# A change to a kernel

A Trainium2 kernel in Tile. Each change is traced through the code before it is run; then its result is given, and at the end why.

## The inputs

From the reference program:

~~~python
D_MODEL = 1024
BATCH = 1
SEQ = 256
DEPTH = 1
D_MIX = D_MODEL
ATT_HEADS = 8
HEAD_DIM = 64
D_ATT = ATT_HEADS * HEAD_DIM
D_CONV = D_MIX - D_ATT
DILATED_PATTERNS = ((128, 1), (512, 4), (2048, 16))
ROPE_THETA = 500000.0
ROT_DIM = HEAD_DIM // 4
CONV_WIDTH = 31
N_MEM = 256
XATT_HEADS = 4
XATT_HEAD_DIM = D_MODEL // XATT_HEADS
D_FF = 4 * D_MODEL
D_IN = 3 * D_ATT + 2 * D_CONV
EPS = 1e-6
NEG_INF = -1e30
DEPTH_2 = 2
D_MIX_2 = D_MODEL
DN_HEADS = 6
DN_WIDTH = DN_HEADS * HEAD_DIM
FX_HEADS = 6
FX_WIDTH = FX_HEADS * HEAD_DIM
POOL_GROUPS = 4
POOL_WIDTH = D_MIX_2 - DN_WIDTH - FX_WIDTH
POOL_GROUP_DIM = POOL_WIDTH // POOL_GROUPS
POOL_WINDOWS = (2, 4, 8, 16)
CONV_WIDTH_2 = 4
DN_CHUNK = 64
FX_BLOCK = 128
D_FF_2 = 2816
N_EXPERTS = 8
TOP_K = 2
D_FF_EXPERT = 1536
N_DENSE = (DEPTH_2 + 1) // 2
N_MOE = DEPTH_2 // 2
N_IN = 4 * DN_WIDTH + 2 * DN_HEADS + 3 * FX_WIDTH + FX_HEADS + POOL_WIDTH
F32 = jnp.float32
_drawn_inputs = setup_inputs
def setup_inputs(seed=0):
    out = dict(first_inputs(seed))
    for name, value in second_inputs(seed + 1).items():
        if name != "x":
            out[name + "_2"] = value
    return out
def setup_inputs(seed=0):
    import zlib
    import numpy as np
    out = dict(_drawn_inputs(seed))
    spreads = {}
    factors = {'norm_mix_g': 3.899,
     'conv_ln_g': 3.298,
     'conv_ln_b': 3.757,
     'norm_x_g': 8.0,
     'norm_mem_g': 8.0,
     'dn_onorm_2': 2.81,
     'fx_qnorm_2': 4.902,
     'fx_knorm_2': 7.517,
     'norm_mlp_g': 3.104}
    for name, (base, spread) in spreads.items():
        noise = np.random.default_rng([zlib.crc32(name.encode()), seed]).standard_normal(out[name].shape)
        drawn = base * np.exp(spread * noise) if base else spread * noise
        out[name] = __import__('jax').numpy.asarray(drawn.astype(out[name].dtype))
    for name, factor in factors.items():
        out[name] = (out[name] * factor).astype(out[name].dtype)
    return out
~~~

## The kernel

This version passes the check below. Parts that the changes do not touch are left out, as marked.

~~~python
import math
import numpy as np
import concourse.bass as bass
import concourse.tile as tile
from concourse import mybir
F32 = mybir.dt.float32
F32R = mybir.dt.float32r
I32 = mybir.dt.int32
AF = mybir.ActivationFunctionType
ALU = mybir.AluOpType
AX = mybir.AxisListType
PSUM = bass.MemoryType.PSUM
P = 128
T = 256
D = 1024
KD = D // P
NH1 = 8
HD = 64
NF1 = 32
XH = 4
NH2 = 6
NP2 = NH2 // 2
DF2 = 2816
NF2 = DF2 // P
NE = 8
DFE = 1536
NFE = DFE // P
CW = 31
EPS = 1e-6
BIG = 1e30
BLK = 8
def _sections():
    secs = []
    def stat(sec, name, idx, nts, nk, korder=None):
        secs.append((sec, [(name, idx, k, [(c * P, P)]) for c in nts for k in (korder or range(nk))]))
    def mov(sec, name, idx, c0, n, width, nk):
        secs.append((sec, [(name, idx, k, [(c0 + j * width, width)]) for j in range(n) for k in range(nk)]))
    ag = [c for i in range(4) for c in (12 + i, 16 + i)]
    stat("ag", "w_in", (0,), ag, KD)
    mov("v", "w_in", (0,), 1024, 1, 512, KD)
    stat("qk", "w_in", (0,), [c for i in range(4) for c in (i, 4 + i)], KD)
    stat("xk", "w_xk", (0,), range(8), KD)
    mov("xv", "w_xv", (0,), 0, 2, 512, KD)
    stat("wo", "w_out", (0,), range(8), KD)
    stat("xq", "w_xq", (0,), range(8), KD)
    stat("xo", "w_xo", (0,), range(8), KD)
    stat("up", "w_up", (0,), range(NF1), KD)
    stat("down", "w_down", (0,), range(8), NF1)
    for l in range(2):
        s = str(l)
        abf = [(1536, 6), (None, 26), (1542, 6), (None, 26), (2700, 6), (None, 58)]
        secs.append(("abf" + s, [("w_in_2", (l,), k, abf) for k in range(KD)]))
        off = {"dq": 0, "dk": 384, "dv": 768, "dz": 1152, "fq": 1548, "fk": 1932, "fv": 2316, "pl": 2706}
        for n, cnt in (("dk", 3), ("dq", 3), ("fq", 3), ("fk", 3), ("dv", 3), ("dz", 3)):
            secs.append((n + s, [("w_in_2", (l,), k, [(off[n] + c * P, P)]) for c in range(cnt) for k in range(KD)]))
        mov("fv" + s, "w_in_2", (l,), off["fv"], 1, 384, KD)
        secs.append(("pl" + s, [("w_in_2", (l,), k, [(off["pl"] + c * P, P)]) for c in range(2) for k in range(KD)]))
        stat("wo" + s, "w_out_2", (l,), range(8), KD)
        if l == 0:
            secs.append(("ffn", [(n, (0,), k, [(c * P, P)]) for c in range(NF2)
                                 for n in ("ffn_gate_2", "ffn_up_2") for k in range(KD)]))
            stat("fd", "ffn_down_2", (0,), range(8), NF2)
    for e in range(NE):
        secs.append((f"eg{e}", [(n, (0, e), k, [(c * 512, 512)]) for c in range(3)
                                for n in ("moe_gate_2", "moe_up_2") for k in range(KD)]))
        mov(f"ed{e}", "moe_down_2", (0, e), 0, 2, 512, NFE)
    return secs
def _plan():
    blocks, where, total = [], {}, 0
    cur, off = None, 0
    for sec, units in _sections():
# ... lines 72 to 74 left out
        for u in units:
# ... lines 76 to 79 left out
            cur.append(u)
            lst.append((len(blocks) - 1, off, w))
            off += w
        where[sec] = lst
# ... lines 84 to 91 left out
def _pack_weights(inp):
    blocks, _, info, total = _plan()
    flat = np.zeros(total, np.float32)
    for b, (o, wd) in zip(blocks, info):
        dst = flat[o:o + wd * P].reshape(P, wd)
        c = 0
        for name, idx, k, segs in b:
            src = inp[name][idx][k * P:(k + 1) * P]
            for c0, n in segs:
                if c0 is not None:
                    dst[:, c:c + n] = src[:, c0:c0 + n]
                c += n
    return flat
def _fm(v):
    return np.ascontiguousarray(v.reshape(-1, P).T)
def _bc(v):
    return np.broadcast_to(v.reshape(1, -1), (P, v.size))
def _param_cols():
    cols = [("mixg", 8), ("xg", 8), ("memg", 8), ("mlpg", 8), ("fing", 8),
            ("cb", 4), ("clg", 4), ("clb", 4), ("cw", 4 * CW)]
    for l in range(2):
        cols += [(f"n1{l}", 8), (f"n2{l}", 8), (f"dc{l}", 36), (f"on{l}", 1), (f"fq{l}", 1), (f"fk{l}", 1),
                 (f"ps{l}", 2), (f"pw{l}", 128), (f"dt{l}", 6), (f"al{l}", 6), (f"fb{l}", 6)]
    cols += [("rt", 64), ("n2b", D)]
    off, o = {}, 0
    for n, w in cols:
        off[n] = (o, w)
        o += w
    return off, o
# ... lines 121 to 123 left out
    def put(name, v):
        o, w = off[name]
        a[:, o:o + w] = v
# ... lines 127 to 151 left out
NBR = 18 + 768
def _const_cols():
    cols = [("qc", 256), ("qs", 256), ("kc", 256), ("ks", 256), ("lm", 512), ("id", 128), ("tri", 256), ("dm", 128),
            ("tu", 128), ("su", 128), ("io", 256), ("md", 128), ("mt", 128), ("eye", 256), ("rc", 512), ("lt", 64)]
    cols += [("br", 18 + 768)]
    off, o = {}, 0
    for n, w in cols:
        off[n] = (o, w)
        o += w
    return off, o
# ... lines 162 to 164 left out
    def put(name, v):
        o, w = off[name]
        a[:, o:o + w] = v
# ... lines 168 to 184 left out
    cnt = np.zeros((T, T))
# ... lines 186 to 200 left out
    one = np.zeros((P, 18))
# ... lines 202 to 216 left out
class _Stream:
    def __init__(self, nc, dram, raws, hi, lo, piece=1024):
        _, self.where, self.info, _ = _plan()
        self.nc, self.dram, self.raws, self.pools, self.piece = nc, dram, raws, (hi, lo), piece
        self.n, self.tiles, self.tag = 0, {}, ""
    def load(self, b):
# ... lines 223 to 226 left out
        raw = ring.tile([P, BLK * P], F32, tag="raw", name=f"raw{self.tag}{b}")
        hi = self.pools[0].tile([P, BLK * P], F32R, tag="whi", name=f"whi{self.tag}{b}")
        lo = self.pools[1].tile([P, BLK * P], F32R, tag="wlo", name=f"wlo{self.tag}{b}")
# ... lines 230 to 234 left out
        self.tiles[b] = (hi, lo)
    def take(self, sec):
        for b, o, w in self.where[sec]:
            if b not in self.tiles:
                self.load(b)
            hi, lo = self.tiles[b]
            yield hi[:, o:o + w], lo[:, o:o + w]
def emit(tc, xT, memT, wts, params, consts, out, tap=None):
# ... lines 243 to 245 left out
    def pool(name, bufs=1, space=None, st=None):
        kw = {} if space is None else {"space": space}
        return (st or es).enter_context(tc.tile_pool(name=name, bufs=bufs, **kw))
# ... lines 249 to 253 left out
    psD = pool("psD", 3, PSUM)
    psF = pool("psF", 2, PSUM)
    uid = [0]
    def nm(s):
        uid[0] += 1
        return f"{s}_{uid[0]}"
    def tl(p, shape, tag, dt=F32, bufs=None):
        kw = {} if bufs is None else {"bufs": bufs}
        return p.tile(shape, dt, tag=tag, name=nm(tag), **kw)
    def bank(which=None):
        return tl(which or psD, [P, 512], "bank")
    V, S, G, PE = nc.vector, nc.scalar, nc.gpsimd, nc.tensor
    def mm(o, l, r, start=True, stop=True, **kw):
        PE.matmul(o, l, r, start=start, stop=stop, **kw)
    sets = {"E": "exp_and_others", "L": "natural_log_exp_and_others", "S": "silu_and_others"}
# ... lines 269 to 271 left out
    def act_set(new):
        if acts["set"] == new:
            return
        pre = S.preload_act_table_set(sets[new]).ins
        for name in acts["used"]:
            tc.add_manual_dep(pre, name, order, reason="table set")
        acts.update(set=new, pre=pre, used=[])
    def actv(o, i, func, **kw):
        need = serves.get(func)
        if need and (acts["set"] or "-") not in need:
            act_set(need[-1])
        ins = S.activation(o, i, func, **kw).ins
        if need and not acts.get("off"):
            tc.add_manual_dep(ins, acts["pre"].name, order, reason="table set")
            acts["used"].append(ins.name)
    def tt(o, a, b, op, eng=None):
        (eng or V).tensor_tensor(out=o, in0=a, in1=b, op=op)
    def stt(o, a, s, b, op0, op1):
        V.scalar_tensor_tensor(out=o, in0=a, scalar=s, in1=b, op0=op0, op1=op1)
    def ttr(o, a, b, op0, op1, init, acc):
        V.tensor_tensor_reduce(out=o, in0=a, in1=b, op0=op0, op1=op1, scale=1.0, scalar=init, accum_out=acc)
# ... lines 293 to 295 left out
    pm = cp.tile([P, pn], F32, name="pm")
    cn -= NBR
    cs = cp.tile([P, cn - NC1], F32, name="cs")
    br = cp.tile([64, NBR], F32R, name="br")
    cs1 = [None]
    def pr(name, a=0, n=None):
        o, w = poff[name]
        return pm[:, o + a:o + (w if n is None else a + n)]
    def cst(name, a=0, n=None):
        o, w = coff[name]
        buf = cs1[0] if o < NC1 else cs
        o -= 0 if o < NC1 else NC1
        return buf[:, o + a:o + (w if n is None else a + n)]
    W = _Stream(nc, wts, [wraw], whi, wlo)
# ... lines 310 to 319 left out
    ones = cp.tile([P, P], F32, name="ones")
    G.memset(ones, 1.0)
    bones = cp.tile([P, P], F32, name="bones")
# ... lines 323 to 325 left out
    pz = [cp.tile([P, 4, P], F32, name=f"pz{c}") for c in range(3)]
    for t in pz:
        G.memset(t, 0.0)
    eps = cp.tile([P, 1], F32, name="eps")
    G.memset(eps, EPS)
    ln8 = cp.tile([P, 1], F32, name="ln8")
    G.memset(ln8, -math.log(8.0))
    ident = cst("id")
    def split(src, hi, lo):
        S.copy(hi, src)
        tt(lo, src, hi.bitcast(F32), ALU.subtract)
    def rsqrt_from(ps, scale, n, tag="rs", bias=None, bufs=3):
        w = tl(sm, [P, n], "lnt" if n == T else "lns")
        actv(w, ps, AF.Ln, bias=eps, scale=scale)
        r = tl(sm, [P, n], tag, bufs=bufs)
        actv(r, w, AF.Exp, bias=0.0 if bias is None else bias, scale=-0.5)
        return r
    def to_cols(r):
        ps = bank(psF)
        for t in range(2):
            PE.transpose(ps[:, t * P:(t + 1) * P], r[:, t * P:(t + 1) * P], ident)
        c = tl(sm, [P, 2], "rcol", bufs=2)
        V.tensor_copy(c, ps[:, 0:T:P])
        return c
    class Norm:
        def __init__(self, g, pe=False):
            self.g, self.pe = g, bank(psF) if pe else None
            self.hi, self.lo, self.acc = [None] * KD, [None] * KD, None
        def chunk(self, c, src, extra=None):
            if c % 2 == 0:
                self.two = [tl(act, [P, 2 * T], f"x{n}{c // 2}", F32R) for n in ("hi", "lo")]
# ... lines 357 to 367 left out
            else:
                a = tl(sm, [P, T], "sqa", bufs=2)
                tt(a, self.acc, sq, ALU.add)
                self.acc = a
        def finish(self, cols=False):
            ps = self.pe
            if ps is None:
                ps = bank(psF)
                mm(ps[:, :T], ones, self.acc)
            self.rstd = rsqrt_from(ps[:, :T], 1.0 / D, T, "rstd", bufs=2)
        def cols(self):
            self.rcol = to_cols(self.rstd)
        def col(self, t):
            return self.rcol[:, t:t + 1]
    def dense_s(sec, hi, lo, nk, evac, nts, hook=None, it=None):
        it = it or W.take(sec)
        for nt in nts:
            ps = bank(psA)[:, :T]
            for k in range(nk):
                wh, wl = next(it)
                mm(ps, wh, hi[k], k == 0, False)
                mm(ps, wh, lo[k], False, False)
                mm(ps, wl, hi[k], False, k == nk - 1)
            evac(nt, ps)
            if hook:
                hook()
        return it
    def dense_m(sec, hi, lo, nk, width, evac, n, hook=None):
        it = W.take(sec)
        for j in range(n):
            pss = [bank(psA), bank(psA)]
            for k in range(nk):
                wh, wl = next(it)
                for t in range(2):
                    ps, sl = pss[t][:, :width], slice(t * P, (t + 1) * P)
                    mm(ps, hi[k][:, sl], wh, k == 0, False)
                    mm(ps, lo[k][:, sl], wh, False, False)
                    mm(ps, hi[k][:, sl], wl, False, k == nk - 1)
            for t in range(2):
                evac(j, t, pss[t][:, :width])
            if hook:
                hook()
    def mids(p, n):
        return ([tl(p, [P, T], f"mhi{c}", F32R) for c in range(n)],
                [tl(p, [P, T], f"mlo{c}", F32R) for c in range(n)])
# ... lines 413 to 415 left out
    with ExitStack() as st:
        at = pool("b1", 1, st=st)
        cs1[0] = at.tile([P, NC1], F32, name="cs1")
# ... lines 419 to 427 left out
        def ev_ag(nt, ps):
            c = nt // 2
            if nt % 2 == 0:
                a = tl(at, [P, T], "ahalf", bufs=2)
                stt(a, ps, 0.5, n1.rstd, ALU.mult, ALU.mult)
                ahalf[c] = a
            else:
                g = tl(at, [P, T], "gate", bufs=2)
                tt(g, ps, n1.rstd, ALU.mult)
                th = tl(at, [P, T], "gth", bufs=2)
                actv(th, g, AF.Tanh, scale=0.5)
                stt(upad[c][:, 15:15 + T], th, 1.0, ahalf[c], ALU.add, ALU.mult)
# ... lines 440 to 442 left out
        brf = at.tile([64, NBR], F32, name="brf")
# ... lines 444 to 447 left out
        def conv_steps():
            for c in range(4):
                a = cacc[c]
                for i in range(CW):
                    wcol = pr("cw", c * CW + i, 1)
                    src = upad[c][:, i:i + T]
                    if i == 0:
                        S.activation(a, src, AF.Identity, bias=pr("cb", c, 1), scale=wcol)
                    else:
                        stt(a, src, wcol, a, ALU.mult, ALU.add)
                    yield
        conv = conv_steps()
        def conv_hook(n=5):
            for _ in range(n):
                if next(conv, "end") == "end":
                    return
        n1.cols()
        vtok = [tl(at, [P, 512], f"vtok{t}") for t in range(2)]
        def ev_v(j, t, ps):
            S.activation(vtok[t], ps, AF.Copy, scale=n1.col(t))
# ... lines 468 to 529 left out
        def ev_xk(nt, ps):
            tt(xk[nt], ps, nmem.rstd, ALU.mult)
        def ev_xv(j, t, ps):
            S.activation(xv[t][:, j * 512:(j + 1) * 512], ps, AF.Copy, scale=nmem.col(t))
# ... lines 534 to 536 left out
        ps = bank()
# ... lines 538 to 546 left out
        ps = bank()
# ... lines 548 to 561 left out
    def residual_dense(sec, hi, lo, nk, norm):
        def ev(nt, ps):
            tt(h[nt], ps, h[nt], ALU.add)
            if norm is not None:
                norm.chunk(nt, h[nt])
        dense_s(sec, hi, lo, nk, ev, range(8))
# ... lines 568 to 573 left out
    with ExitStack() as st:
        at = pool("b1x", 1, st=st)
        xq = [tl(at, [P, T], f"xq{c}") for c in range(8)]
        mhi, mlo = mids(at, 8)
        def ev_xq(nt, ps):
            tt(xq[nt], ps, nx.rstd, ALU.mult)
        itq = W.take("xq")
        for hd in range(XH):
# ... lines 582 to 602 left out
            po = bank()
            for dc in range(2):
                for kt_ in range(2):
                    mm(po[:, dc * T:(dc + 1) * T], xv[kt_][:, (2 * hd + dc) * P:(2 * hd + dc + 1) * P],
                       pt[:, kt_ * T:(kt_ + 1) * T], kt_ == 0, kt_ == 1)
            for dc in range(2):
                split(po[:, dc * T:(dc + 1) * T], mhi[2 * hd + dc], mlo[2 * hd + dc])
        nmlp = Norm(lambda c: pr("mlpg", c, 1))
        residual_dense("xo", mhi, mlo, KD, nmlp)
    st1.close()
# ... lines 613 to 615 left out
    gg = cp.tile([P, 8], F32, name="gg")
    tt(gg, pr("fing"), pr("n10"), ALU.mult)
    with ExitStack() as st:
        at = pool("b1m", 1, st=st)
        uhi = [tl(at, [P, T], f"uhi{c}", F32R) for c in range(NF1)]
        ulo = [tl(at, [P, T], f"ulo{c}", F32R) for c in range(NF1)]
        r2 = tl(at, [P, T], "r2")
        tt(r2, nmlp.rstd, nmlp.rstd, ALU.mult)
        def ev_up(nt, ps):
            r = tl(at, [P, T], "relu", bufs=2)
            S.activation(r, ps, AF.Relu)
            v = tl(at, [P, T], "relu2", bufs=2)
            tt(v, r, r, ALU.mult)
            split(v, uhi[nt], ulo[nt])
        dense_s("up", nmlp.hi, nmlp.lo, KD, ev_up, range(NF1))
        nfin = Norm(lambda c: gg[:, c:c + 1])
        facc = [None]
        def ev_down(nt, ps):
            t = h[nt]
            tmp = tl(sm, [P, T], "rs", bufs=3)
            tt(tmp, ps, r2, ALU.mult)
            tt(t, tmp, h[nt], ALU.add)
            nfin.chunk(nt, t)
            sq = tl(sm, [P, T], "sq", bufs=3)
            S.activation(sq, t, AF.Square, scale=pr("fing", nt, 1))
            if facc[0] is None:
                facc[0] = sq
            else:
                a = tl(sm, [P, T], "fsa", bufs=2)
                tt(a, facc[0], sq, ALU.add)
                facc[0] = a
        dense_s("down", uhi, ulo, NF1, ev_down, range(8))
    nfin.finish()
    ps = bank()
    mm(ps[:, :T], ones, facc[0])
    fr2 = tl(sm, [P, T], "fr2", bufs=1)
    tt(fr2, nfin.rstd, nfin.rstd, ALU.mult)
    tt(fr2, ps[:, :T], fr2, ALU.mult)
    rx = rsqrt_from(fr2, 1.0 / D, T)
    rfin = nfin.rstd
    rin = tl(sm, [P, T], "rin", bufs=1)
    tt(rin, rx, rfin, ALU.mult)
    for c in range(KD):
        stt(h[c], h[c], pr("fing", c, 1), rfin, ALU.mult, ALU.mult)
    if tap and tap("x1", h):
        return es.close()
    nrm = nfin
    nrm.rstd = rin
    nrm.cols()
    def mixer(l, norm2):
        s = str(l)
        hi, lo, rstd = nrm.hi, nrm.lo, nrm.rstd
        with ExitStack() as st:
            dn = pool("dn" + s, 1, st=st)
            dr = pool("dr" + s, 1, bass.MemoryType.DRAM, st=st)
            dd = dr.tile([12, P * 129], F32, name="dd" + s)
            dz = dr.tile([96, 256], F32, name="dz" + s)
            mhi, mlo = [None] * 8, [None] * 8
            def mid(c, th, tlo):
                mhi[c] = tl(dn, [P, T], th, F32R)
                mlo[c] = tl(dn, [P, T], tlo, F32R)
                return mhi[c], mlo[c]
            def t2(tag, shape=None, dt=F32, bufs=1):
                return tl(dn, shape or [P, T], tag, dt, bufs)
            abf = t2("cva", bufs=2)
            def ev_abf(nt, ps):
                tt(abf, ps, rstd, ALU.mult)
            dense_s("abf" + s, hi, lo, KD, ev_abf, (0,))
            ps = bank()
            for t in range(2):
                PE.transpose(ps[:, t * P:(t + 1) * P], abf[:, t * P:(t + 1) * P], ident)
            pt = ps[:, :T].rearrange("p (t f) -> p t f", t=2)
            def b3(ap, n=6):
                return ap.unsqueeze(1).to_broadcast([P, 2, n])
            xa = t2("ga0", [P, 2, 12])
            rt = t2("rt", [P, 2, 18])
            rhl = t2("rhl", [P, 2, 64])
            G.memset(rhl, 0.0)
            tt(xa[:, :, 0:6], pt[:, :, 0:6], b3(pr("dt" + s)), ALU.add)
            stt(xa[:, :, 6:12], pt[:, :, 64:70], -1.0, b3(pr("fb" + s)), ALU.mult, ALU.subtract)
            eb = t2("geb", [P, 2, 6])
            actv(eb, pt[:, :, 32:38], AF.Exp, scale=-1.0)
            V.tensor_scalar_add(eb, eb, 1.0)
            V.reciprocal(rt[:, :, 0:6], eb)
            ax = t2("ga1", [P, 2, 12])
            stt(ax, xa, -1.0, xa, ALU.mult, ALU.max)
            ex = t2("ga2", [P, 2, 12])
            actv(ex, ax, AF.Exp, scale=-1.0)
            u1 = t2("ga3", [P, 2, 12])
            V.tensor_scalar_add(u1, ex, 1.0)
            lg = t2("ga4", [P, 2, 12])
            actv(lg, u1, AF.Ln)
            nd = t2("ga5", [P, 2, 12])
            stt(nd, u1, -1.0, ex, ALU.add, ALU.subtract)
            V.reciprocal(u1, u1)
            tt(nd, nd, u1, ALU.mult)
            tt(lg, lg, nd, ALU.subtract)
            stt(lg, xa, 0.0, lg, ALU.max, ALU.add)
            ea = t2("gea", [P, 6])
            actv(ea, pr("al" + s), AF.Exp)
            gl = t2("gl", [P, 2, 12])
            stt(gl[:, :, 0:6], lg[:, :, 0:6], -1.0, b3(ea), ALU.mult, ALU.mult)
            V.tensor_scalar_mul(gl[:, :, 6:12], lg[:, :, 6:12], -1.0)
            ps = bank()
            mm(ps[:, 0:12], cst("tu"), gl[:, 0, :])
            mm(ps[:, 12:24], cst("tu"), gl[:, 1, :], True, False)
            mm(ps[:, 18:24], ones, gl[:, 0, 6:12], False, True)
            mm(ps[:, 24:30], ones, gl[:, 0, 0:6])
            V.tensor_copy(rt[:, :, 6:18], ps[:, 0:24].rearrange("p (t f) -> p t f", t=2))
            kdf = t2("kdf", [P, 6])
            tt(kdf, ps[:, 24:30], rt[:, 0, 6:12], ALU.subtract)
            actv(kdf, kdf, AF.Exp)
            rhi = rhl[:, :, 0:18]
            S.copy(rhi.bitcast(F32R), rt)
            tt(rhl[:, :, 32:50].bitcast(F32R), rt, rhi, ALU.subtract)
            ps = bank()
            for t in range(2):
                PE.transpose(ps[:64, t * P:(t + 1) * P], rhl[:, t, :], ident)
            rows = t2("rows", [64, T], F32R)
            V.tensor_copy(rows, ps[:64, :T])
            def spread(o, i):
                mm(o, br[:, i:i + 1].to_broadcast([64, P]), rows)
            cwh = t2("cwh", [P, 36])
            V.tensor_scalar_mul(cwh, pr("dc" + s), 0.5)
            ypads = [t2(f"ypad{i}", [P, T + 3]) for i in range(2)]
            for y in ypads:
                G.memset(y[:, 0:3], 0.0)
            ncv = [0]
            def conv_silu(ci, ps, dst):
                y = ypads[ncv[0] % 2]
                ncv[0] += 1
                tt(y[:, 3:], ps, rstd, ALU.mult)
                a = t2("cva", bufs=2)
                S.activation(a, y[:, 0:T], AF.Copy, scale=cwh[:, 4 * ci:4 * ci + 1])
                for i in range(1, 4):
                    stt(a, y[:, i:i + T], cwh[:, 4 * ci + i:4 * ci + i + 1], a, ALU.mult, ALU.add)
                th = t2("cvt", bufs=2)
                actv(th, a, AF.Tanh)
                stt(dst, th, 1.0, a, ALU.add, ALU.mult)
            def rn_of(src, scale, psp, tag, bias=None):
                sq = t2(tag, bufs=2)
                S.activation(sq, src, AF.Square)
                ps = bank(psp)
                mm(ps[:, :T], bones, sq)
                return rsqrt_from(ps[:, :T], scale, T, "rs", bias)
            kT = [t2(f"kT{c}") for c in range(3)]
            kbq = [t2(f"kbq{c}", [P, 2, 2, P]) for c in range(3)]
            vT = [t2(f"vT{c}") for c in range(3)]
            v3 = lambda a: a.rearrange("p (n t) -> p n t", n=2)
            act_set("E")
            dense_s("dk" + s, hi, lo, KD, lambda nt, ps: conv_silu(3 + nt, ps, kT[nt]), range(3))
            dense_s("dq" + s, hi, lo, KD, lambda nt, ps: conv_silu(nt, ps, vT[nt]), range(3))
            act_set("L")
            for c in range(3):
                rn = rn_of(kT[c], 1.0, psD, "l2s")
                tt(kT[c], kT[c], rn, ALU.mult)
                ps = bank()
                mm(ps[:, :T], br[:, 18 + c * P:18 + (c + 1) * P], rows)
                tt(kbq[c][:, :, 0, :], v3(kT[c]), v3(ps[:, :T]), ALU.mult)
                rn = rn_of(vT[c], 1.0, psD, "l2s")
                stt(kbq[c][:, :, 1, :], v3(vT[c]), 0.125, v3(rn), ALU.mult, ALU.mult)
            b4 = lambda a, n=4: a.unsqueeze(1).to_broadcast([P, n, P])
            g4 = lambda a: a.rearrange("p (n i) -> p n i", n=4)
            fl = lambda a: a.rearrange("p n i -> p (n i)")
            qk = [t2(f"qk{hd}", [P, 2, P]) for hd in range(6)]
            Xs, Xts, As = [], [], []
            sub = t2("pws", [96, 16, 16], bufs=2)
            for c in range(3):
                psg = bank()
                for j in range(2):
                    hd = 2 * c + j
                    spread(psg[:, j * T:(j + 1) * T], 6 + hd)
                dec = t2("w4", [P, 2, 2, P], bufs=4)
                for j in range(2):
                    for n in range(2):
                        stt(dec[:, j, n, :], psg[:, j * T + n * P:j * T + (n + 1) * P], rt[:, n, 6 + 2 * c + j:7 + 2 * c + j],
                            cst("dm"), ALU.subtract, ALU.add)
                actv(dec, dec, AF.Exp)
                At = t2("w4", [P, 4, P], bufs=4)
                for j in range(2):
                    hd, hs = 2 * c + j, slice(64 * j, 64 * j + 64)
                    ps = bank()
                    for n in range(2):
                        mm(ps[:, n * T:(n + 1) * T], kT[c][hs, n * P:(n + 1) * P], kbq[c][hs, n, :, :])
                    p4 = ps.rearrange("p (n a i) -> p n a i", n=2, a=2)
                    tt(At[:, 2 * j:2 * j + 2], p4[:, :, 0, :], dec[:, j], ALU.mult)
                    tt(qk[hd], p4[:, :, 1, :], dec[:, j], ALU.mult)
                ps = bank()
                for i in range(4):
                    PE.transpose(ps[:, i * P:(i + 1) * P], At[:, i, :], ident)
                A = t2(f"A{c}", [P, 4, P])
                S.copy(A, g4(ps))
                nc.scalar.dma_start(out=bass.AP(dd.tensor, dd.offset + 4 * c * P * 129, [[P, P], [P * 129, 4], [1, P]]), in_=At)
                nc.scalar.dma_start(out=sub[32 * c:32 * c + 32],
                                    in_=bass.AP(dd.tensor, dd.offset + 4 * c * P * 129, [[16 * 129, 32], [P, 16], [1, 16]]))
                As.append(A)
            z = t2("cva", [96, 16, 16], bufs=2)
            V.tensor_copy(z, cst("eye")[:96].rearrange("p (c r) -> p c r", c=16))
            w = t2("pws", [96, 16, 16], bufs=2)
            for r in range(1, 16):
                stt(w[:, :r, :r], z[:, :r, :r], -1.0, sub[:, :r, r].unsqueeze(1).to_broadcast([96, r, r]), ALU.mult, ALU.mult)
                V.tensor_reduce(out=z[:, :r, r:r + 1], in_=w[:, :r, :r], axis=AX.X, op=ALU.add)
            nc.scalar.dma_start(out=dz, in_=z.rearrange("p c r -> p (c r)"))
            zc = t2("cvt", [P, 12, 16], bufs=2)
            nc.scalar.dma_start(out=zc, in_=bass.AP(dz.tensor, dz.offset, [[16, P], [2048, 12], [1, 16]]))
            for c in range(3):
                X = t2(f"X{c}", [P, 4, P])
                Xt = t2(f"Xt{c}", [P, 4, P])
                tt(Xt.rearrange("p n (b r) -> p n b r", b=8), zc[:, 4 * c:4 * c + 4].unsqueeze(2).to_broadcast([P, 4, 8, 16]),
                   cst("md").rearrange("p (b r) -> p b r", b=8).unsqueeze(1).to_broadcast([P, 4, 8, 16]), ALU.mult)
                V.transpose(out=fl(X), in_=fl(Xt))
                Xs.append(X)
                Xts.append(Xt)
            for c in range(3):
                A, X, Xt = As[c], Xs[c], Xts[c]
                ps = bank()
                for i in range(4):
                    mm(ps[:, i * P:(i + 1) * P], A[:, i, :], Xt[:, i, :])
                pp = t2("w4", [P, 4, P], bufs=4)
                tt(pp, g4(ps), b4(cst("mt")), ALU.mult)
                ps = bank()
                for i in range(4):
                    mm(ps[:, i * P:(i + 1) * P], X[:, i, :], pp[:, i, :])
                tt(Xt, Xt, g4(ps), ALU.subtract)
                V.transpose(out=fl(X), in_=fl(Xt))
            lo2 = ((slice(0, 32), slice(32, 64)), (slice(64, 96), slice(96, 128)))
            for c in range(3):
                A, X, Xt = As[c], Xs[c], Xts[c]
# ... lines 844 to 846 left out
                for r, q in lo2:
                    S.copy(pz[c][r, :, q], g4(ps)[r, :, q])
                ps = bank()
                for i in range(4):
# ... lines 851 to 854 left out
                for r, q in lo2:
                    S.activation(Xt[r, :, q], g4(ps)[r, :, q], AF.Copy, scale=-1.0)
                S.activation(X[32:64, :, 0:32], g4(ps2)[32:64, :, 0:32], AF.Copy, scale=-1.0)
            for c in range(3):
                A, X, Xt = As[c], Xs[c], Xts[c]
# ... lines 860 to 865 left out
                for i in range(4):
                    mm(ps[:64, i * HD:(i + 1) * HD], X[:64, i, :64], p64[:64, i, :])
                S.activation(Xt[:64, :, 64:], ps[:64, :T].rearrange("p (n i) -> p n i", n=4), AF.Copy, scale=-1.0)
            qn = [t2(f"fqn{c}") for c in range(3)]
            kn = [t2(f"fkn{c}") for c in range(3)]
            def ev_f(dst, g, bias):
                def ev(nt, ps):
                    tt(dst[nt], ps, rstd, ALU.mult)
                    rn = rn_of(dst[nt], 1.0 / HD, psF, "l2s", bias)
                    stt(dst[nt], dst[nt], pr(g + s), rn, ALU.mult, ALU.mult)
                return ev
            dense_s("fq" + s, hi, lo, KD, ev_f(qn, "fq", ln8), range(3))
            dense_s("fk" + s, hi, lo, KD, ev_f(kn, "fk", None), range(3))
            fv = [t2(f"fv{t}", [P, 384]) for t in range(2)]
            def ev_fv(j, t, ps):
                S.activation(fv[t], ps, AF.Copy, scale=nrm.col(t))
            dense_m("fv" + s, hi, lo, KD, 384, ev_fv, 1)
            for c in range(3):
                psc = bank(psF)
                for j in range(2):
                    spread(psc[:, j * T:(j + 1) * T], 12 + 2 * c + j)
                cms = []
                for j in range(2):
                    hd = 2 * c + j
                    cm = t2("cm", [P, 384], bufs=2)
                    stt(cm[:, 0:P], psc[:, j * T:j * T + P], rt[:, 0, 12 + hd:13 + hd], cst("tri", P, P), ALU.subtract, ALU.add)
                    stt(cm[:, P:], psc[:, j * T:(j + 1) * T], rt[:, 1, 12 + hd:13 + hd], cst("tri"), ALU.subtract, ALU.add)
                    cms.append(cm)
                pts = []
                for j in range(2):
                    hd, hs = 2 * c + j, slice(64 * j, 64 * j + 64)
                    ps = bank(psF)
                    mm(ps[:, 0:P], qn[c][hs, 0:P], kn[c][hs, 0:P])
                    mm(ps[:, P:P + T], qn[c][hs, P:T], kn[c][hs, :])
                    cm = cms[j]
                    p = t2("fp", [P, 384], bufs=2)
                    mx = t2("fmx", [P, 4], bufs=4)
                    segs = (slice(0, P), slice(P, P + T))
                    for q in range(2):
                        ttr(p[:, segs[q]], ps[:, segs[q]], cm[:, segs[q]], ALU.subtract, ALU.max, -BIG, mx[:, q:q + 1])
                    V.tensor_scalar_mul(mx[:, 0:2], mx[:, 0:2], -1.0)
                    for q in range(2):
                        actv(p[:, segs[q]], p[:, segs[q]], AF.Exp, bias=mx[:, q:q + 1], accum_out=mx[:, 2 + q:3 + q])
                    V.reciprocal(mx[:, 2:4], mx[:, 2:4])
                    for q in range(2):
                        V.tensor_scalar_mul(p[:, segs[q]], p[:, segs[q]], mx[:, 2 + q:3 + q])
                    pt_ps = bank(psF)
                    for i in range(3):
                        PE.transpose(pt_ps[:, i * P:(i + 1) * P], p[:, i * P:(i + 1) * P], ident)
                    pt_ = t2("fpt", [P, 384], bufs=2)
                    S.copy(pt_, pt_ps[:, :384])
                    pts.append(pt_)
                po = bank(psF)
                for j in range(2):
                    hs = slice(64 * j, 64 * j + 64)
                    vs = slice(c * P + 64 * j, c * P + 64 * j + 64)
                    mm(po[hs, 0:T], fv[0][:, vs], pts[j][:, 0:T], True, False)
                    mm(po[hs, P:T], fv[1][:, vs], pts[j][:, T:384], False, True)
                split(po[:, :T], *mid(3 + c, f"fqn{c}", f"fkn{c}"))
            act_set("E")
            vT = [t2(f"vT{c}") for c in range(3)]
            dense_s("dv" + s, hi, lo, KD, lambda nt, ps: conv_silu(6 + nt, ps, vT[nt]), range(3))
            zs = [t2(f"z{c}") for c in range(3)]
            def ev_z(nt, ps):
                z = zs[nt]
                stt(z, ps, 0.5, rstd, ALU.mult, ALU.mult)
                th = t2("cvt", bufs=2)
                actv(th, z, AF.Tanh)
                stt(z, th, 1.0, z, ALU.add, ALU.mult)
            dense_s("dz" + s, hi, lo, KD, ev_z, range(3))
            vb = [t2(f"vb{n}", [P, 6, HD]) for n in range(2)]
            b64 = lambda a: a.unsqueeze(2).to_broadcast([P, 6, HD])
            h6 = lambda a: a[:, :384].rearrange("p (h d) -> p h d", h=6)
            for n in range(2):
                ps = bank()
                for c in range(3):
                    PE.transpose(ps[:, c * P:(c + 1) * P], vT[c][:, n * P:(n + 1) * P], ident)
                tt(vb[n], h6(ps), b64(rt[:, n, 0:6]), ALU.mult)
            ps = bank()
            for c in range(3):
                PE.transpose(ps[:, c * P:(c + 1) * P], kT[c][:, 0:P], ident)
            kd = t2("kd", [P, 6, HD])
            tt(kd, h6(ps), b64(kdf), ALU.mult)
# ... lines 949 to 951 left out
            eg = t2("eg", [P, 3, P])
            actv(eg, ps[:, :384].rearrange("p (c i) -> p c i", c=3), AF.Exp)
            kbe = t2("X1", [P, 3, P])
            qd = t2("X2", [P, 3, P])
            for c in range(3):
                tt(kbe[:, c, :], kbq[c][:, 1, 0, :], eg[:, c, :], ALU.mult)
                tt(qd[:, c, :], kbq[c][:, 1, 1, :], eg[:, c, :], ALU.mult)
            ps = bank()
            for hd in range(6):
                mm(ps[:, hd * HD:(hd + 1) * HD], Xts[hd // 2][:, 2 * (hd % 2), :], vb[0][:, hd, :])
            vn0 = t2("A0", [P, 6, HD])
            S.copy(vn0, h6(ps))
            ps = bank()
            for hd in range(6):
                mm(ps[64 * (hd % 2):64 * (hd % 2) + 64, (hd // 2) * HD:(hd // 2 + 1) * HD], kd[:, hd, :], vn0[:, hd, :])
            st_ = t2("st", [P, 3, HD])
            S.copy(st_, ps[:, :192].rearrange("p (c d) -> p c d", c=3))
            r1 = t2("A2", [P, 6, HD])
            for j in range(2):
                ps = bank()
                hs = slice(64 * j, 64 * j + 64)
                for c in range(3):
                    mm(ps[:, c * HD:(c + 1) * HD], kbe[hs, c, :], st_[hs, c, :])
                tt(r1[:, j::2, :], vb[1][:, j::2, :], ps[:, :192].rearrange("p (c d) -> p c d", c=3), ALU.subtract)
            ps = bank()
            for hd in range(6):
                mm(ps[:, hd * HD:(hd + 1) * HD], Xts[hd // 2][:, 2 * (hd % 2) + 1, :], r1[:, hd, :])
            vn1 = t2("A1", [P, 6, HD])
            S.copy(vn1, h6(ps))
            ot = [t2(f"vT{c}") for c in range(3)]
            for c in range(3):
                ps = bank()
                for j in range(2):
                    hd, hs = 2 * c + j, slice(64 * j, 64 * j + 64)
                    mm(ps[hs, :P], vn0[:, hd, :], qk[hd][:, 0, :])
                    mm(ps[hs, P:T], vn1[:, hd, :], qk[hd][:, 1, :], True, False)
                    mm(ps[hs, P:T], st_[hs, c, :], qd[hs, c, :], False, True)
                S.copy(ot[c], ps[:, :T])
            def ev_pl(nt, ps):
                x = t2("px", [P, T + 16], bufs=2)
                G.memset(x[:, 0:16], 0.0)
                tt(x[:, 16:], ps, rstd, ALU.mult)
                ws = t2("pws", bufs=2)
                a = x
                for lvl in range(4):
                    d = 1 << lvl
                    b = t2(f"pa{lvl % 2}", [P, T + 16])
                    G.memset(b[:, 0:16], 0.0)
                    tt(b[:, 16:], a[:, 16:], a[:, 16 - d:16 - d + T], ALU.add)
                    a = b
                    if lvl // 2 == nt:
                        g = slice(64 * (lvl % 2), 64 * (lvl % 2) + 64)
                        tt(ws[g], a[g, 16:], cst("rc", nt * T, T)[g], ALU.mult)
                    if lvl == 2 * nt + 1:
                        break
                tt(ws, ws, x[:, 16:], ALU.subtract)
                ps = bank(psF)
                for j in range(2):
                    hs = slice(64 * j, 64 * j + 64)
                    mm(ps[hs, :T], pr("pw" + s, nt * HD, HD)[hs], ws[hs])
                y = t2("pws", bufs=2)
                V.tensor_scalar_mul(y, ps[:, :T], pr("ps" + s, nt, 1))
                split(y, *mid(6 + nt, f"mh{nt}", f"ml{nt}"))
            dense_s("pl" + s, hi, lo, KD, ev_pl, range(2))
            act_set("L")
            for c in range(3):
                rn = rn_of(ot[c], 1.0 / HD, psD, "l2s")
                stt(ot[c], ot[c], pr("on" + s), rn, ALU.mult, ALU.mult)
                tt(ot[c], ot[c], zs[c], ALU.mult)
                split(ot[c], *mid(c, f"kT{c}", f"kbq{c}"))
            if l:
                norm2.n2b = [t2("w4", [P, 512], bufs=4) for _ in range(2)]
                for i in range(2):
                    nc.sync.dma_start(out=norm2.n2b[i], in_=params[:, pn + 512 * i:pn + 512 * (i + 1)])
            residual_dense("wo" + s, mhi, mlo, KD, norm2)
    nrm2 = Norm(lambda c: pr("n20", c, 1))
    mixer(0, nrm2)
    nrm = nrm2
# ... lines 1030 to 1032 left out
    with ExitStack() as st:
        at = pool("ff", 1, st=st)
# ... lines 1035 to 1037 left out
        def ev_gu(nt, ps):
            c = nt // 2
            if nt % 2 == 0:
                g = tl(at, [P, T], "fg", bufs=2)
                tt(g, ps, nrm.rstd, ALU.mult)
                actv(g, g, AF.Silu)
                tt(g, g, nrm.rstd, ALU.mult, G)
                gs[c] = g
            else:
                u = tl(at, [P, T], "fu", bufs=2)
                tt(u, ps, gs[c], ALU.mult)
                split(u, uhi[c], ulo[c])
        dense_s("ffn", nrm.hi, nrm.lo, KD, ev_gu, range(2 * NF2))
        nn = Norm(lambda c: pr("n11", c, 1))
        residual_dense("fd", uhi, ulo, NF2, nn)
    act_set("L")
    nn.finish()
    nn.cols()
# ... lines 1056 to 1058 left out
    class Route:
        def __init__(self):
            self.lg, self.acc = None, None
        def chunk(self, c, src):
            if self.lg is None:
                self.lg = bank(psF)
            x = tl(sm, [P, T], "rs", bufs=3)
            S.activation(x, src, AF.Copy, scale=pr("n21", c, 1))
            mm(self.lg[:NE, :T], pr("rt", c * NE, NE), x, c == 0, c == KD - 1)
            sq = tl(sm, [P, T], "sq", bufs=3)
            S.activation(sq, src, AF.Square)
            if self.acc is None:
                self.acc = sq
            else:
                a = tl(sm, [P, T], "sqa", bufs=2)
                tt(a, self.acc, sq, ALU.add)
                self.acc = a
            if c % 4 == 3:
# ... lines 1077 to 1090 left out
    mo = pool("mo")
    def t3(tag, shape, dt=F32, bufs=1):
        return tl(mo, shape, tag, dt, bufs)
    cr = [t3("onr", [P, P], F32R), t3("sur", [P, P], F32R)]
    G.tensor_copy(cr[0], ones)
    G.tensor_copy(cr[1], cst("su"))
    xnh, xnl = ([[t3(f"xn{n}{2 * t + c}", [P, 2 * T], F32R) for c in range(2)] for t in range(2)] for n in "hl")
    lgs = t3("lgs", [NE, T])
    V.tensor_copy(lgs, route.lg[:NE, :T])
    ps = bank(psF)
# ... lines 1101 to 1115 left out
    V.tensor_reduce(out=rank, in_=cmpa, axis=AX.X, op=ALU.add)
    selr = t3("sel", [P, 2, NE], F32R)
    V.tensor_single_scalar(selr, rank, 1.5, op=ALU.is_lt)
    sel = selr.bitcast(F32)
    ps = bank(psF)
# ... lines 1121 to 1128 left out
    V.tensor_reduce(out=cmax, in_=ps[:, 2 * NE:3 * NE], axis=AX.X, op=ALU.max)
# ... lines 1130 to 1140 left out
    V.tensor_reduce(out=rm[:, 0:2], in_=lgt, axis=AX.X, op=ALU.max)
# ... lines 1142 to 1144 left out
    V.tensor_reduce(out=rm[:, 2:4], in_=lgt, axis=AX.X, op=ALU.add)
# ... lines 1146 to 1149 left out
    V.tensor_reduce(out=rm[:, 0:2], in_=gate, axis=AX.X, op=ALU.add)
    V.reciprocal(rm[:, 0:2], rm[:, 0:2])
    tt(gate, gate, bc8(rm[:, 0:2]), ALU.mult)
    mo2 = pool("mo2")
    def t3(tag, shape, dt=F32, bufs=1):
        return tl(mo2, shape, tag, dt, bufs)
    W.raws = [wraw, pool("mraw", 3)]
    def experts(s0, tg):
        W.tiles, W.tag = {}, tg
# ... lines 1159 to 1228 left out
def _arrays(inputs):
    inp = {k: np.asarray(v) for k, v in inputs.items()}
    fmx = lambda a: np.ascontiguousarray(a[0].T.reshape(KD, P, T).transpose(1, 0, 2).reshape(P, KD * T))
    return {"in_x_dram": fmx(inp["x"]), "in_mem_dram": fmx(inp["mem"]), "in_w_dram": _pack_weights(inp),
            "in_p_dram": _pack_params(inp), "in_c_dram": _consts()}
def kernel(**inputs):
    import concourse.bacc as bacc
    from concourse.bass_utils import run_bass_kernel_spmd
    arrays = _arrays(inputs)
    nc = bacc.Bacc("TRN2", target_bir_lowering=False, num_devices=1)
    args = [nc.dram_tensor(n, a.shape, mybir.dt.from_np(a.dtype), kind="ExternalInput").ap() for n, a in arrays.items()]
    o = nc.dram_tensor("out_0_dram", (T, D), F32, kind="ExternalOutput").ap()
    with tile.TileContext(nc) as tc:
        emit(tc, *args, o)
    r = run_bass_kernel_spmd(nc, [arrays], core_ids=[0])
    return r.results[0]["out_0_dram"].reshape(1, T, D)
~~~

## The check

Each version is built for the chip and then run in the instruction-level simulator with its race detector on. The run must end, and the outputs must be finite and agree with the reference within bounds. A version can fail by a data race, a semaphore race, a deadlock, NaN or inf, wrong values, a read of memory that it has not written, or a refusal by the build. The simulator fills memory that was never written with NaN and refuses most reads of bytes that still belong to an earlier tile. Tile gives a tile its slot at its first write; tiles of one tag take their slots in the order in which the code first writes them, while other ready work may be reordered; a deadlock over slots is found when the kernel is built.

## Change 1, to the kernel above

~~~diff
--- before.py
+++ after.py
@@ -51,7 +51,7 @@
         abf = [(1536, 6), (None, 26), (1542, 6), (None, 26), (2700, 6), (None, 58)]
         secs.append(("abf" + s, [("w_in_2", (l,), k, abf) for k in range(KD)]))
         off = {"dq": 0, "dk": 384, "dv": 768, "dz": 1152, "fq": 1548, "fk": 1932, "fv": 2316, "pl": 2706}
-        for n, cnt in (("dk", 3), ("dq", 3), ("fq", 3), ("fk", 3), ("dv", 3), ("dz", 3)):
+        for n, cnt in (("dk", 3), ("fq", 3), ("fk", 3), ("dq", 3), ("dv", 3), ("dz", 3)):
             secs.append((n + s, [("w_in_2", (l,), k, [(off[n] + c * P, P)]) for c in range(cnt) for k in range(KD)]))
         mov("fv" + s, "w_in_2", (l,), off["fv"], 1, 384, KD)
         secs.append(("pl" + s, [("w_in_2", (l,), k, [(off["pl"] + c * P, P)]) for c in range(2) for k in range(KD)]))
@@ -681,6 +681,35 @@
             def ev_abf(nt, ps):
                 tt(abf, ps, rstd, ALU.mult)
             dense_s("abf" + s, hi, lo, KD, ev_abf, (0,))
+            cwh = t2("cwh", [P, 36])
+            V.tensor_scalar_mul(cwh, pr("dc" + s), 0.5)
+            ypads = [t2(f"ypad{i}", [P, T + 3]) for i in range(2)]
+            for y in ypads:
+                G.memset(y[:, 0:3], 0.0)
+            ncv = [0]
+            def conv_silu(ci, ps, dst):
+                y = ypads[ncv[0] % 2]
+                ncv[0] += 1
+                tt(y[:, 3:], ps, rstd, ALU.mult)
+                a = t2("cva", bufs=2)
+                S.activation(a, y[:, 0:T], AF.Copy, scale=cwh[:, 4 * ci:4 * ci + 1])
+                for i in range(1, 4):
+                    stt(a, y[:, i:i + T], cwh[:, 4 * ci + i:4 * ci + i + 1], a, ALU.mult, ALU.add)
+                th = t2("cvt", bufs=2)
+                actv(th, a, AF.Tanh)
+                stt(dst, v3(th), 1.0, v3(a), ALU.add, ALU.mult)
+            v3 = lambda a: a.rearrange("p (n t) -> p n t", n=2)
+            def rn_of(src, scale, psp, tag, bias=None):
+                sq = t2(tag, bufs=2)
+                S.activation(sq if len(src.shape) == 2 else v3(sq), src, AF.Square)
+                ps = bank(psp)
+                mm(ps[:, :T], bones, sq)
+                return rsqrt_from(ps[:, :T], scale, T, "rs", bias)
+            kT = [t2(f"kT{c}") for c in range(3)]
+            kbq = [t2(f"kbq{c}", [P, 2, 2, P]) for c in range(3)]
+            act_set("E")
+            dense_s("dk" + s, hi, lo, KD, lambda nt, ps: conv_silu(3 + nt, ps, v3(kT[nt])), range(3))
+            act_set("L")
             ps = bank()
             for t in range(2):
                 PE.transpose(ps[:, t * P:(t + 1) * P], abf[:, t * P:(t + 1) * P], ident)
@@ -735,71 +764,38 @@
             V.tensor_copy(rows, ps[:64, :T])
             def spread(o, i):
                 mm(o, br[:, i:i + 1].to_broadcast([64, P]), rows)
-            cwh = t2("cwh", [P, 36])
-            V.tensor_scalar_mul(cwh, pr("dc" + s), 0.5)
-            ypads = [t2(f"ypad{i}", [P, T + 3]) for i in range(2)]
-            for y in ypads:
-                G.memset(y[:, 0:3], 0.0)
-            ncv = [0]
-            def conv_silu(ci, ps, dst):
-                y = ypads[ncv[0] % 2]
-                ncv[0] += 1
-                tt(y[:, 3:], ps, rstd, ALU.mult)
-                a = t2("cva", bufs=2)
-                S.activation(a, y[:, 0:T], AF.Copy, scale=cwh[:, 4 * ci:4 * ci + 1])
-                for i in range(1, 4):
-                    stt(a, y[:, i:i + T], cwh[:, 4 * ci + i:4 * ci + i + 1], a, ALU.mult, ALU.add)
-                th = t2("cvt", bufs=2)
-                actv(th, a, AF.Tanh)
-                stt(dst, th, 1.0, a, ALU.add, ALU.mult)
-            def rn_of(src, scale, psp, tag, bias=None):
-                sq = t2(tag, bufs=2)
-                S.activation(sq, src, AF.Square)
-                ps = bank(psp)
-                mm(ps[:, :T], bones, sq)
-                return rsqrt_from(ps[:, :T], scale, T, "rs", bias)
-            kT = [t2(f"kT{c}") for c in range(3)]
-            kbq = [t2(f"kbq{c}", [P, 2, 2, P]) for c in range(3)]
-            vT = [t2(f"vT{c}") for c in range(3)]
-            v3 = lambda a: a.rearrange("p (n t) -> p n t", n=2)
-            act_set("E")
-            dense_s("dk" + s, hi, lo, KD, lambda nt, ps: conv_silu(3 + nt, ps, kT[nt]), range(3))
-            dense_s("dq" + s, hi, lo, KD, lambda nt, ps: conv_silu(nt, ps, vT[nt]), range(3))
-            act_set("L")
             for c in range(3):
                 rn = rn_of(kT[c], 1.0, psD, "l2s")
                 tt(kT[c], kT[c], rn, ALU.mult)
                 ps = bank()
                 mm(ps[:, :T], br[:, 18 + c * P:18 + (c + 1) * P], rows)
                 tt(kbq[c][:, :, 0, :], v3(kT[c]), v3(ps[:, :T]), ALU.mult)
-                rn = rn_of(vT[c], 1.0, psD, "l2s")
-                stt(kbq[c][:, :, 1, :], v3(vT[c]), 0.125, v3(rn), ALU.mult, ALU.mult)
             b4 = lambda a, n=4: a.unsqueeze(1).to_broadcast([P, n, P])
             g4 = lambda a: a.rearrange("p (n i) -> p n i", n=4)
             fl = lambda a: a.rearrange("p n i -> p (n i)")
-            qk = [t2(f"qk{hd}", [P, 2, P]) for hd in range(6)]
+            qk = [t2(f"qk{c}", [P, 4, P]) for c in range(3)]
             Xs, Xts, As = [], [], []
             sub = t2("pws", [96, 16, 16], bufs=2)
+            def products(c, a):
+                ps = bank()
+                for j in range(2):
+                    hs = slice(64 * j, 64 * j + 64)
+                    for n in range(2):
+                        i = 2 * j + n
+                        mm(ps[:, i * P:(i + 1) * P], kT[c][hs, n * P:(n + 1) * P], kbq[c][hs, n, a, :])
+                return g4(ps)
             for c in range(3):
                 psg = bank()
                 for j in range(2):
-                    hd = 2 * c + j
-                    spread(psg[:, j * T:(j + 1) * T], 6 + hd)
-                dec = t2("w4", [P, 2, 2, P], bufs=4)
+                    spread(psg[:, j * T:(j + 1) * T], 6 + 2 * c + j)
+                dec = qk[c]
                 for j in range(2):
                     for n in range(2):
-                        stt(dec[:, j, n, :], psg[:, j * T + n * P:j * T + (n + 1) * P], rt[:, n, 6 + 2 * c + j:7 + 2 * c + j],
-                            cst("dm"), ALU.subtract, ALU.add)
+                        stt(dec[:, 2 * j + n, :], psg[:, j * T + n * P:j * T + (n + 1) * P],
+                            rt[:, n, 6 + 2 * c + j:7 + 2 * c + j], cst("dm"), ALU.subtract, ALU.add)
                 actv(dec, dec, AF.Exp)
                 At = t2("w4", [P, 4, P], bufs=4)
-                for j in range(2):
-                    hd, hs = 2 * c + j, slice(64 * j, 64 * j + 64)
-                    ps = bank()
-                    for n in range(2):
-                        mm(ps[:, n * T:(n + 1) * T], kT[c][hs, n * P:(n + 1) * P], kbq[c][hs, n, :, :])
-                    p4 = ps.rearrange("p (n a i) -> p n a i", n=2, a=2)
-                    tt(At[:, 2 * j:2 * j + 2], p4[:, :, 0, :], dec[:, j], ALU.mult)
-                    tt(qk[hd], p4[:, :, 1, :], dec[:, j], ALU.mult)
+                tt(At, products(c, 0), dec, ALU.mult)
                 ps = bank()
                 for i in range(4):
                     PE.transpose(ps[:, i * P:(i + 1) * P], At[:, i, :], ident)
@@ -876,10 +872,28 @@
                 return ev
             dense_s("fq" + s, hi, lo, KD, ev_f(qn, "fq", ln8), range(3))
             dense_s("fk" + s, hi, lo, KD, ev_f(kn, "fk", None), range(3))
+            act_set("E")
+            dense_s("dq" + s, hi, lo, KD, lambda nt, ps: conv_silu(nt, ps, kbq[nt][:, :, 1, :]), range(3))
+            vT = [t2(f"vT{c}") for c in range(3)]
+            dense_s("dv" + s, hi, lo, KD, lambda nt, ps: conv_silu(6 + nt, ps, v3(vT[nt])), range(3))
+            zs = [t2(f"z{c}") for c in range(3)]
+            def ev_z(nt, ps):
+                z = zs[nt]
+                stt(z, ps, 0.5, rstd, ALU.mult, ALU.mult)
+                th = t2("cvt", bufs=2)
+                actv(th, z, AF.Tanh)
+                stt(z, th, 1.0, z, ALU.add, ALU.mult)
+            dense_s("dz" + s, hi, lo, KD, ev_z, range(3))
             fv = [t2(f"fv{t}", [P, 384]) for t in range(2)]
             def ev_fv(j, t, ps):
                 S.activation(fv[t], ps, AF.Copy, scale=nrm.col(t))
             dense_m("fv" + s, hi, lo, KD, 384, ev_fv, 1)
+            act_set("L")
+            for c in range(3):
+                q = kbq[c][:, :, 1, :]
+                rn = rn_of(q, 1.0, psD, "l2s")
+                stt(q, q, 0.125, v3(rn), ALU.mult, ALU.mult)
+                tt(qk[c], products(c, 1), qk[c], ALU.mult)
             for c in range(3):
                 psc = bank(psF)
                 for j in range(2):
@@ -922,17 +936,6 @@
                     mm(po[hs, 0:T], fv[0][:, vs], pts[j][:, 0:T], True, False)
                     mm(po[hs, P:T], fv[1][:, vs], pts[j][:, T:384], False, True)
                 split(po[:, :T], *mid(3 + c, f"fqn{c}", f"fkn{c}"))
-            act_set("E")
-            vT = [t2(f"vT{c}") for c in range(3)]
-            dense_s("dv" + s, hi, lo, KD, lambda nt, ps: conv_silu(6 + nt, ps, vT[nt]), range(3))
-            zs = [t2(f"z{c}") for c in range(3)]
-            def ev_z(nt, ps):
-                z = zs[nt]
-                stt(z, ps, 0.5, rstd, ALU.mult, ALU.mult)
-                th = t2("cvt", bufs=2)
-                actv(th, z, AF.Tanh)
-                stt(z, th, 1.0, z, ALU.add, ALU.mult)
-            dense_s("dz" + s, hi, lo, KD, ev_z, range(3))
             vb = [t2(f"vb{n}", [P, 6, HD]) for n in range(2)]
             b64 = lambda a: a.unsqueeze(2).to_broadcast([P, 6, HD])
             h6 = lambda a: a[:, :384].rearrange("p (h d) -> p h d", h=6)
@@ -983,8 +986,8 @@
                 ps = bank()
                 for j in range(2):
                     hd, hs = 2 * c + j, slice(64 * j, 64 * j + 64)
-                    mm(ps[hs, :P], vn0[:, hd, :], qk[hd][:, 0, :])
-                    mm(ps[hs, P:T], vn1[:, hd, :], qk[hd][:, 1, :], True, False)
+                    mm(ps[hs, :P], vn0[:, hd, :], qk[c][:, 2 * j, :])
+                    mm(ps[hs, P:T], vn1[:, hd, :], qk[c][:, 2 * j + 1, :], True, False)
                     mm(ps[hs, P:T], st_[hs, c, :], qd[hs, c, :], False, True)
                 S.copy(ot[c], ps[:, :T])
             def ev_pl(nt, ps):
@@ -1013,7 +1016,6 @@
                 V.tensor_scalar_mul(y, ps[:, :T], pr("ps" + s, nt, 1))
                 split(y, *mid(6 + nt, f"mh{nt}", f"ml{nt}"))
             dense_s("pl" + s, hi, lo, KD, ev_pl, range(2))
-            act_set("L")
             for c in range(3):
                 rn = rn_of(ot[c], 1.0 / HD, psD, "l2s")
                 stt(ot[c], ot[c], pr("on" + s), rn, ALU.mult, ALU.mult)
~~~

### Trace

1. Hunks, in order.
- `_sections`: `dq` moves behind `fq` and `fk` in the packed weights.
- Before the gate code: `cwh`, `ypads`, `conv_silu`, `v3`, `rn_of`, `kT` and `kbq` move up, and the `dk` projection runs between `ev_abf` and the `abf` transposes, inside table sets E then L. Tags: cva, cvt, kT, kbq.
- Middle: the old `dq` projection into `vT` goes. `qk` becomes three `[P, 4, P]` tiles. `products(c, a)` is new and writes one psD bank. `dec` now lives in `qk[c]`.
- After `fk`: `dq` goes into `kbq[nt][:, :, 1, :]`, and `dv`, `dz` and `fv` follow. Then comes set L, q normalisation, and `products(c, 1)` times `qk[c]`.
- The old `dv`/`dz` block goes, the output matmuls index `qk[c][:, 2 * j, :]` and `2 * j + 1`, and the late `act_set("L")` goes.

2. Do the weights match their consumers? Section order is now abf, dk, fq, fk, dq, dv, dz, fv, pl, wo. The code takes `"abf"`, `"dk"`, `"fq"`, `"fk"`, `"dq"`, `"dv"`, `"dz"`, `"fv"`, `"pl"`, `"wo"`. `take` finds each unit by name through `self.where[sec]`, and `_pack_weights` uses the same plan. For dq, c=0..2 with k=0..7 gives 24 units, and `dense_s` takes 24. The body of `load` is partly left out, but consumption is now monotone, so this closes.

3. Can tag cva (two slots) lock up with `abf` alive across `dk`? `abf` takes one slot. The convolution tile of nt=0 takes the other and ends at `stt(dst, v3(th), 1.0, v3(a), ...)`. The tile of nt=1 needs a free slot. The first convolution tile frees one, with no need for `abf`. Even if `abf` had to go first, its last readers are `PE.transpose(..., abf[...], ident)`. They need only `abf`, `ident` and a psD bank, and nothing from the dk convolutions, so they are ready work. No cycle shows. Tag cvt holds only short-lived `th` here.

4. Are the new names bound before use? `v3` is assigned after the body of `conv_silu` but before the first `dense_s("dk")` call, and the closure looks it up then. `kT[nt]` has 256 columns, so `v3` gives `[P,2,128]`, as do `v3(th)` and `v3(a)`. For q, `kbq[nt][:, :, 1, :]` is `[P,2,128]` with row stride 256. In `rn_of`, a 2-D source keeps `sq` flat and q uses `v3(sq)`. Both orders run token 0..255, so `mm(ps[:, :T], bones, sq)` sees the right columns. All are fp32 SBUF operands from partition 0, legal on VectorE and ScalarE.

5. Is any part of `kbq` read unwritten? Half 0 is written by `tt(kbq[c][:, :, 0, :], ...)` before `products(c, 0)`, which reads only `a=0`. Half 1 is written by `dq`, then scaled in place by 0.125 and `v3(rn)`, then read with `a=1`. `kbe` and `qd` read `[:,1,0,:]` and `[:,1,1,:]` later. Every byte has its writer, and the late reuse of tag kbq comes after these reads.

6. Does `qk[c]` keep the decay long enough? Index `2*j+n` is filled for (0,0), (0,1), (1,0), (1,1) at 0, 1, 2, 3. Exp covers all four, `At` reads them, and the later `tt(qk[c], products(c, 1), qk[c], ALU.mult)` updates in place. Output head j reads 2j for n=0 and 2j+1 for n=1. That matches. Storage for `qk` stays 6 KiB per partition: six tiles of 1 KiB before, three of 2 KiB now. Tag w4 keeps its size.

7. Table sets: `dk` Tanh runs under E and the gate Exp/Ln under L. The fq/fk norms are L, `dq`/`dv`/`dz` Tanh are E, and q norms, attention Exp and final norms are L. `act_set` orders each preload after the used instructions. The removed late L call is covered, because no set E request follows the new one within the mixer.

8. Which array tiles and banks does `products` use? The lines are `ps = bank()` once, then for j and n `mm(ps[:, i * P:(i + 1) * P], kT[c][hs, n * P:(n + 1) * P], kbq[c][hs, n, a, :])`. With c=0, a=0:
- j=0, n=0: operands on partitions 0-63, output partitions 0-127, columns 0-127.
- j=0, n=1: the same rows, columns 128-255.
- j=1, n=0: operands on partitions 64-127, output partitions 0-127, columns 256-383.
- j=1, n=1: rows 64-127, columns 384-511.

The columns total 512 fp32, exactly one 2 KiB bank. The row position follows the operands' start partition, so the first pair sits in row tile 0 and the second in row tile 64. All four write all four quadrants of one bank.

9. Does anything order matmul 1 (row tile 0) before matmul 2 (row tile 64)? They have different operands, disjoint output columns, the same engine and adjacent issue. No data dependency joins them, and the dependency tracking gives two TensorE instructions queue order only. The Trainium skill's TensorE page states that matmuls in distinct row groups run concurrently, starting about 4 ns apart. In-order completion does not keep their write streams apart. Its PSUM page states that different row tiles may not access one bank at the same time, that software must order them, and that two such writes in one bank and quadrant raise a collision. Disjoint columns do not help. Each streams 128 columns, far above the 1-2 columns where only wrong sums appear.

10. Could the removed form have had the same pairing? It took `ps = bank()` inside `for j`, so each bank held only one `hs`: both n calls used the same rows. Other printed sites keep apart too. `r1` takes a bank per j, and the attention scores take `bank(psF)` per j. `spread` always uses rows 0-63. In `ev_pl`, the two row halves write different output quadrants, `ps[hs, :T]`. Only `products` puts two row tiles of one tiling mode on the same quadrants of a bank.

11. Could a wait fall between the j=0 and j=1 calls by chance? Each `kT[c]` and `kbq[c]` half is written by one instruction over all partitions, so matmul 0's inputs already satisfy matmul 2's. The bank is acquired at matmul 0. Nothing separates them, in any of the six calls per mixer.

12. The accumulation bits: each call is a complete group with start and stop, and no partial sum is reopened. A later start clears bits but not data, so the values would be right if the writes were ordered.

13. Weighing: order of weights, slots, shapes, decay reuse and table sets all close. The open fault is the merged bank in `products`, first met at `products(0, 0)` of mixer 0, present on every schedule that issues the pair back to back. The forecast is a PSUM bank conflict between unordered TensorE writes. The remaining doubt is whether the pair overlaps in simulated time and is reported.

Verdict before the run: it fails with a data race (chance of passing: 10 in 100).

### Result

The version failed with a data race.

~~~text
PsumBankConflict: PSUM bank conflict (core 0): PE WRITE(bank_632_5427) and the earlier PE WRITE(bank_632_5427) both use PSUM bank 3, partitions 0-31, and nothing orders them: the earlier instruction is PE instruction #3246 and engine PE is only synchronized with PE instructions through #3235. PSUM collision: two Tensor Engine matmuls from different row tiles (stationary operands at SBUF partitions 0 and 64, tiling mode 64x128) write the same PSUM bank quadrant (partitions 0-127 and 0-127) without ordering. The PE array runs different row tiles of one tiling mode concurrently; on trn2 this is NRT error 1004 (PSUM_COLLISION) at 4 or more fp32 columns per matmul and silently wrong sums at 1-2 columns.
Prior Instruction I-5429 :  PE Matmult out=[dt.float32@bank_632_5427_set+128:[[512, 128], [1, 128]]] in=[dt.float32@kbq0_583_5205_set+256:[[512, 64], [1, 128]], dt.float32@kT0_580_5202_set+128:[[256, 64], [1, 128]]] start_tensor_calc=True stop_tensor_calc=True tile_size=(64, 128) tile_position=(0, 0) 
Current Instruction I-5430 :  PE Matmult out=[dt.float32@bank_632_5427_set+256:[[512, 128], [1, 128]]] in=[dt.float32@kbq0_583_5205_set+32768:[[512, 64], [1, 128]], dt.float32@kT0_580_5202_set+16384:[[256, 64], [1, 128]]] start_tensor_calc=True stop_tensor_calc=True tile_size=(64, 128) tile_position=(64, 0) 
~~~

## Trying a fix

Steps 8 and 9 found this fault: I-5429 is j=0, n=1 at row position 0, I-5430 is j=1, n=0 at row position 64. Both write bank 3 through `bank_632_5427`, at column offsets 128 and 256, and PE instruction #3246 is unordered, with synchronization only through #3235.

~~~diff
--- before.py
+++ after.py
@@ -777,12 +777,11 @@
             Xs, Xts, As = [], [], []
             sub = t2("pws", [96, 16, 16], bufs=2)
-            def products(c, a):
-                ps = bank()
+            def products(c, a, o):
                 for j in range(2):
                     hs = slice(64 * j, 64 * j + 64)
+                    ps = bank()
                     for n in range(2):
-                        i = 2 * j + n
-                        mm(ps[:, i * P:(i + 1) * P], kT[c][hs, n * P:(n + 1) * P], kbq[c][hs, n, a, :])
-                return g4(ps)
+                        mm(ps[:, n * P:(n + 1) * P], kT[c][hs, n * P:(n + 1) * P], kbq[c][hs, n, a, :])
+                    tt(o[:, 2 * j:2 * j + 2], v3(ps[:, :T]), qk[c][:, 2 * j:2 * j + 2], ALU.mult)
             for c in range(3):
                 psg = bank()
@@ -796,5 +795,5 @@
                 actv(dec, dec, AF.Exp)
                 At = t2("w4", [P, 4, P], bufs=4)
-                tt(At, products(c, 0), dec, ALU.mult)
+                products(c, 0, At)
                 ps = bank()
                 for i in range(4):
@@ -894,5 +893,5 @@
                 rn = rn_of(q, 1.0, psD, "l2s")
                 stt(q, q, 0.125, v3(rn), ALU.mult, ALU.mult)
-                tt(qk[c], products(c, 1), qk[c], ALU.mult)
+                products(c, 1, qk[c])
             for c in range(3):
                 psc = bank(psF)
~~~

Each row half now has its own psD bank, so two row tiles never share a live bank; reuse waits for the VectorE product that reads it. Both calls, a=0 and a=1, are mended. Slices 2j to 2j+1 keep the decay order, and the in-place update touches only its own half. Two short-lived banks per call fit the three psD slots. The remaining risk is a later fault in the moved q and table-set code, which the stopped run did not reach. Chance of passing: 88 in 100.

The patched version passed the check.

The pass confirms separate banks per row half and the new weight order on the simulator; the patched version was not run on a chip. The `products(c, 1, qk[c])` half was not tested alone. The patch cures the fault and gives up the single merged product. "never share a live bank" holds inside `products`, not in the whole kernel: in `ev_pl` both halves write one bank through `ps[hs, :T]`, in different quadrants.

## Why change 1 failed

The deciding rule is in the message and in the Trainium skill's PSUM page: different row tiles of one tiling mode may not write one bank and quadrant at the same time, disjoint columns or not, and software must order them. Before the change, `ps = bank()` inside `for j` gave each row half its own bank. A chip would meet the fault: at 128 columns per matmul both sources give a collision, error 1004.

The trace in hindsight. The forecast was right, by the real cause. Steps 8 and 9 decided it, and the message names the very pair of step 9. The recounts hold: 24 weight units, 6 KiB for `qk`, 512 columns in one bank, six calls per mixer. Step 2 leaned partly on the left-out body of `load`, and the "Only `products`" of step 10 could cover only printed matmuls. The result settles the doubt of step 13: the pair is reported. The trace named no second fault, and the patched version passed with the weight order, tag lifetimes and decay reuse of steps 2 to 7 unchanged.

To carry over. When a change merges matmul outputs into one PSUM bank, list the stationary operand's start partition and row count for each matmul. Different row tiles of one tiling mode that write a common quadrant of one bank need separate banks, separate quadrants, a real wait or an explicit drain, even at disjoint columns.
